# A change to a kernel

A Trainium2 kernel in raw Bass for eight cores. Each change is traced through the code before it is run; then its result is given, and at the end why.

## The inputs

From the reference program:

~~~python
D_MODEL = 1024
BATCH = 8
SEQ = 4096
DEPTH = 1
ATTN_WIDTH = D_MODEL // 2
HGRN_WIDTH = D_MODEL - ATTN_WIDTH
MIX_WIDTH = ATTN_WIDTH + HGRN_WIDTH
ATTN_HEAD_DIM = 64
ATTN_HEADS = ATTN_WIDTH // ATTN_HEAD_DIM
HGRN_EXPAND = 128
HGRN_HEADS = HGRN_WIDTH // HGRN_EXPAND
DILATED_PATTERNS = ((128, 1), (512, 4), (2048, 16))
ATTN_BLOCK = 128
ROPE_THETA = 500000.0
ROPE_DIMS = ATTN_HEAD_DIM // 4
HGRN_CHUNK = 64
NORM_EPS = 1e-6
IN_COLS = 4 * ATTN_WIDTH + 4 * HGRN_WIDTH
def setup_inputs(seed: int = 0) -> dict:
    key = jax.random.key(seed)
    ks = jax.random.split(key, 10)
    x = jax.random.normal(ks[0], (BATCH, SEQ, D_MODEL), jnp.float32)
    offset = jax.random.randint(ks[1], (BATCH, 1), 0, 4096, dtype=jnp.int32)
    positions = (offset + jnp.arange(SEQ, dtype=jnp.int32)[None, :]).astype(jnp.int32)
    w_in = jax.random.normal(ks[2], (DEPTH, D_MODEL, IN_COLS), jnp.float32) * D_MODEL ** -0.5
    w_out = jax.random.normal(ks[3], (DEPTH, MIX_WIDTH, D_MODEL), jnp.float32) * MIX_WIDTH ** -0.5
    mix_norm_w = 1.0 + 0.02 * jax.random.normal(ks[4], (DEPTH, D_MODEL), jnp.float32)
    attn_out_norm_w = 1.0 + 0.02 * jax.random.normal(ks[5], (DEPTH, ATTN_WIDTH), jnp.float32)
    hgrn_out_norm_w = 1.0 + 0.02 * jax.random.normal(ks[6], (DEPTH, HGRN_WIDTH), jnp.float32)
    hgrn_lb_raw = 0.1 * jax.random.normal(ks[7], (DEPTH + 1, HGRN_WIDTH), jnp.float32)
    final_norm_w = 1.0 + 0.02 * jax.random.normal(ks[8], (D_MODEL,), jnp.float32)
    return {"x": x, "positions": positions, "w_in": w_in, "w_out": w_out,
            "mix_norm_w": mix_norm_w, "attn_out_norm_w": attn_out_norm_w,
            "hgrn_out_norm_w": hgrn_out_norm_w, "hgrn_lb_raw": hgrn_lb_raw,
            "final_norm_w": final_norm_w}
~~~

## The kernel

This version passes the check below. Parts that the changes do not touch are left out, as marked.

~~~python
import contextlib
import numpy as np
import concourse.bass as bass
import concourse.mybir as mybir
from concourse.bass_utils import run_bass_kernel_spmd
F32 = mybir.dt.float32
BF16 = mybir.dt.bfloat16
I32 = mybir.dt.int32
AF = mybir.ActivationFunctionType
ALU = mybir.AluOpType
D = 1024
EPS = 1e-6
# ... lines 13 to 22 left out
C_AW = 8
# ... lines 24 to 34 left out
def _const_table():
    c = np.zeros((128, NCST), np.float32)
    p = np.arange(128)
    half = 8
# ... lines 39 to 52 left out
def build(S=4096):
# ... lines 54 to 56 left out
    x_d = nc.dram_tensor("x", [S, D], F32, kind="ExternalInput").ap()
    pos_d = nc.dram_tensor("pos", [128, S // 16], I32, kind="ExternalInput").ap()
    win_d = nc.dram_tensor("w_in", [D, 4096], F32, kind="ExternalInput").ap()
    wout_d = nc.dram_tensor("w_out", [D, D], F32, kind="ExternalInput").ap()
# ... lines 61 to 64 left out
    v_d = nc.dram_tensor("v_scr", [S, 768], BF16, kind="Internal").ap()
    sg_d = nc.dram_tensor("sg_scr", [4, 128, S], BF16, kind="Internal").ap()
    yh_d = nc.dram_tensor("yh_scr", [4, 128, S], BF16, kind="Internal").ap()
    cs_t = nc.dram_tensor("cs_scr", [2, 8, S], F32, kind="Internal")
    cs_d = cs_t.ap()
    x_v = x_d.rearrange("(n j p) d -> n p j d", j=4, p=128)
    out_v = out_d.rearrange("(n j p) d -> n p j d", j=4, p=128)
    win_v = win_d.rearrange("(dc p) c -> p dc c", p=128)
    wout_v = wout_d.rearrange("(mc p) c -> mc p c", p=128)
    yh_v = yh_d.rearrange("h p t -> p h t")
    rot_v = qk_d.rearrange("b (h e) t -> (b h) e t", h=2)
    c1, c2, c3 = _split_2pi()
    H4 = range(4)
    stack = contextlib.ExitStack()
    with stack:
        def sem(name):
            return stack.enter_context(nc.semaphore(name))
        def pool_of(st_):
            def sb(name, shape, dt):
                return st_.enter_context(nc.sbuf_tensor(name, list(shape), dt))
# ... lines 85 to 87 left out
        sb, _ = pool_of(stack)
        CST = sb("CST", [128, 32], F32)
# ... lines 90 to 92 left out
        sb, ps = pool_of(ph)
        KINDS = ("F", "Q", "V", "aq", "ak", "av", "G", "ag")
        WCOL = {"F": 2560, "Q": 2048, "V": 3072, "G": 3584, "aq": 0, "ak": 512, "av": 1024, "ag": 1536}
        W = {k: sb("W_" + k, [128, 8, 512], BF16) for k in KINDS}
# ... lines 97 to 132 left out
        Y1 = [sb(f"Y1_{h}", [128, 512], F32) for h in H4]
# ... lines 134 to 152 left out
        tpi = Y1[0].bitcast(I32)[:, 0:256]
        cosc, sinc = LNR[0][:, 0:256], LNR[1][:, 0:256]
        ph.close()
# ... lines 156 to 180 stand in the diff
        Rrb = sb("Rrb", [128, 512], F32)
        Y1b = sb("Y1b", [128, 512], F32)
        sgl = [sb(f"sgl{i}", [128, 512], BF16) for i in range(2)]
        yT = sb("yT", [128, 4, S], BF16)
        WO = sb("WO", [128, 8, 1024], BF16)
        wso = sb("wso", [128, 1024], F32)
        fnw = sb("fnw_sb", [128, D], F32)
        yhl = [sb(f"yhl{i}", [128, 4, 512], BF16) for i in range(2)]
# ... lines 189 to 193 left out
        pO = [ps(f"pO{i}", [128, 2, 512], F32) for i in range(2)]
        bs.close()
        NZ = 6
        cs = contextlib.ExitStack()
        sb, ps = pool_of(cs)
        zt = [sb(f"zt{i}", [128, 1024], F32) for i in range(NZ)]
# ... lines 200 to 220 left out
        s_xt = [sem(f"xt{j}") for j in H4]
# ... lines 222 to 251 left out
        s_sum = sem("sum")
# ... lines 253 to 267 left out
        s_RO = sem("RO")
        s_roo = sem("roo")
        s_AM = sem("AM")
# ... lines 271 to 278 stand in the diff
        s_mskD = sem("mskD")
        s_mskP = sem("mskP")
        s_pv = sem("pv")
        s_ev = sem("ev")
        s_sgl = [sem(f"sgl{i}") for i in range(2)]
        s_SQY = sem("SQY")
        s_pU = sem("pU")
        s_LNRb = sem("LNRb")
        s_Rrb = sem("Rrb")
        s_Y1b = sem("Y1b")
        s_yT = sem("yT")
        s_wso = sem("wso")
        s_WO = sem("WO")
        s_fnw = sem("fnw")
        s_yhl = [sem(f"yhl{i}") for i in range(2)]
        s_zt = [sem(f"zt{i}") for i in range(NZ)]
        s_pc = sem("pc")
# ... lines 296 to 300 left out
        s_out = [sem(f"out{i}") for i in range(NZ)]
# ... lines 302 to 306 left out
        for h in H4:
            SLOT["F", h] = 2 * h
            SLOT["Q", h] = 2 * h + 1
        for n, k in enumerate(("V", "aq", "ak", "av", "G", "ag")):
            for u in H4:
# ... lines 312 to 316 left out
        PIECES = [(k, m) for k in KINDS for m in H4]
# ... lines 318 to 322 left out
        def sp_p(e):
            e.dma_start(out=CST[:], in_=cst_d[:, 0:32]).then_inc(s_cst, 16)
# ... lines 325 to 417 left out
        def pe_p(e):
# ... lines 419 to 422 left out
            def proj(st, k, u, evicted):
# ... lines 424 to 432 left out
                for dc in range(8):
                    if k in ("V", "av"):
                        ins = e.matmul(out=pp[b][:], lhsT=act[:, dc, u * 128:(u + 1) * 128], rhs=W[k][:, dc, :], start=(dc == 0), stop=(dc == 7))
                    else:
                        ins = e.matmul(out=pp[b][:], lhsT=W[k][:, dc, u * 128:(u + 1) * 128], rhs=act[:, dc, :], start=(dc == 0), stop=(dc == 7))
                ins.then_inc(s_pj, 1)
            def x_tr(st, j):
# ... lines 440 to 443 left out
                for dc in range(8):
                    ins = e.transpose(out=ptr[:, dc * 128:(dc + 1) * 128], in_=hn[n % 2][:, dc * 128:(dc + 1) * 128], identity=identb[:])
# ... lines 446 to 454 left out
            def intra(st, h):
# ... lines 456 to 462 left out
                for a in range(0, 512, 128):
                    m, b = a + 64, a + 128
                    ins = e.matmul(out=pa[:, m:b], lhsT=kinv[i % 2][:, a:b], rhs=qdec[:, h, m:b], start=True, stop=True)
                ins.then_inc(s_pa, 1)
            def state_in(st, h):
# ... lines 468 to 472 left out
                for c in H4:
                    ins = e.matmul(out=pkv[:, c, :], lhsT=kT[i % 2][:, c, :], rhs=Vt[:, c, h * 128:(h + 1) * 128], start=True, stop=True)
                ins.then_inc(s_pkv, 1)
            def outputs(st, h):
# ... lines 477 to 482 left out
                for j in H4:
                    js = slice(j * 128, (j + 1) * 128)
                    e.matmul(out=po[b][:, js], lhsT=Vt[:, j, h * 128:(h + 1) * 128], rhs=attm[b][:, j, :], start=(j == 0), stop=False)
                    ins = e.matmul(out=po[b][:, js], lhsT=stB[b][:, j, :], rhs=qdec[:, h, js], start=False, stop=(j == 3))
# ... lines 487 to 554 left out
        def act_p(e):
# ... lines 556 to 592 left out
            def weights(n):
                k, m = PIECES[n]
                e.wait_ge(s_wst[n % NW], 16 * (n // NW + 1))
                e.activation(out=W[k][:, 2 * m + 1, :], in_=wst[n % NW][:, 1, :], func=AF.Copy, scale=CST[:, C_G + 2 * m + 1:C_G + 2 * m + 2]).then_inc(s_WA, 1)
            def state_b(st, h):
# ... lines 598 to 601 left out
                for c in H4:
                    if c:
                        e.wait_ge(s_U, 4 * i + c)
                    src = stC[:, h, :] if c == 0 else stS[i % 2][:, c - 1, :]
                    e.activation(out=stB[i % 2][:, c, :], in_=src, func=AF.Copy, scale=gt[:, h, c:c + 1]).then_inc(s_stB, 1)
# ... lines 607 to 618 left out
            def values_a(st, j):
# ... lines 620 to 625 left out
                dst = bass.AP(vst[n % 2], 0, [[768, 128], [192, 4], [128, 2], [1, 64]])
                e.activation(out=dst, in_=t.rearrange("p (c h e) -> p c h e", c=4, h=2), func=AF.Copy).then_inc(s_vst, 1)
            def first_keys_queries():
                for b in range(2):
                    e.wait_ge(s_qo[b], 16 * NST)
                    e.wait_ge(s_ko[b], 16 * NST)
                    e.wait_ge(s_vo[b], 16 * NST)
# ... lines 633 to 644 stand in the diff
                    e.wait_ge(s_E1, i - 2)
                    e.wait_ge(s_Mt, 2 * (i - 2))
                e.wait_ge(s_TH, i + 1)
                e.activation(out=CUM[i % 3][:], in_=TH[:, h, :], func=AF.Ln, scale=lbA[:, h:h + 1], bias=lbB[:, h:h + 1]).then_inc(s_LF, 1)
            def decays(st, h):
# ... lines 650 to 653 left out
                e.activation(out=E2[i % 2][:], in_=CUM[i % 3][:], func=AF.Exp, scale=-1.0, bias=lnA[:, h:h + 1]).then_inc(s_E2, 1)
# ... lines 655 to 668 left out
            def square(st, h):
# ... lines 670 to 673 left out
                e.activation(out=SQ[:], in_=po[i % 2][:], func=AF.Square).then_inc(s_SQ, 1)
            def norm(st, h):
# ... lines 676 to 681 left out
                e.activation(out=LNR[i % 2][:], in_=pa[:], func=AF.Ln, scale=1.0 / 128, bias=eps_ap).then_inc(s_LNR, 1)
                e.wait_ge(s_LNR, i + 1)
                e.activation(out=LNR[i % 2][:], in_=LNR[i % 2][:], func=AF.Exp, scale=-0.5).then_inc(s_Rr, 1)
            e.wait_ge(s_tmp4, 1)
            e.activation(out=tmp4b[:], in_=tmp4[:], func=AF.Tanh, scale=0.5).then_inc(s_tmp4b, 1)
# ... lines 687 to 771 left out
        def dve_p(e):
# ... lines 773 to 814 left out
            def values(st, j):
                n = 4 * st + j
                e.wait_ge(s_pj, gidx(st, "V", j) + 1)
                if st:
                    e.wait_ge(s_po, 4 * st)
                e.tensor_copy(out=Vt[:, j, :], in_=bank_of(st, "V", j)[:]).then_inc(s_Vt, 1)
# ... lines 821 to 858 left out
            def states(st, h):
# ... lines 860 to 864 left out
                for c in H4:
                    src = stC[:, h, :] if c == 0 else stS[i % 2][:, c - 1, :]
                    dst = stC[:, h, :] if c == 3 else stS[i % 2][:, c, :]
# ... lines 868 to 876 left out
            def scale(st, h):
# ... lines 878 to 957 left out
        def pool_p(e):
# ... lines 959 to 962 left out
            def state_b(st, h):
# ... lines 964 to 967 left out
                for c in H4:
                    src = stC[:, h, :] if c == 0 else stS[i % 2][:, c - 1, :]
# ... lines 970 to 981 left out
            def gated(st, h):
# ... lines 983 to 987 left out
                e.tensor_tensor(out=yh[i % 2][:], in0=Y1[h][:], in1=SG[:, h, :], op=ALU.mult).then_inc(s_yh, 1)
            def rotate(st):
# ... lines 990 to 995 left out
                e.tensor_tensor(out=ra, in0=RT1[:], in1=COS, op=ALU.mult).then_inc(s_rab, 1)
                e.tensor_tensor(out=rb, in0=RT2[:], in1=SIN, op=ALU.mult).then_inc(s_rab, 1)
# ... lines 998 to 1000 left out
                e.tensor_tensor(out=ra, in0=RT2[:], in1=COS, op=ALU.mult).then_inc(s_rab, 1)
                e.tensor_tensor(out=rb, in0=RT1[:], in1=SIN, op=ALU.mult).then_inc(s_rab, 1)
                e.wait_ge(s_rab, n + 4)
                e.tensor_tensor(out=RO2[:], in0=ra, in1=rb, op=ALU.add).then_inc(s_RO, 1)
            for n, (t, val) in enumerate(((stC, 0.0), (attm[0], 0.0), (attm[1], 0.0), (vst[0], 1.0), (vst[1], 1.0))):
# ... lines 1006 to 1010 left out
            for st in range(NST):
# ... lines 1012 to 1021 left out
                else:
                    for h in H4:
# ... lines 1024 to 1030 left out
                for h in H4:
                    gated(st, h)
            e.wait_ge(s_yh, 4 * NST)
# ... lines 1034 to 1054 stand in the diff
            return slice(s0, s0 + d * 127 + 1, d)
        def queries(b, d, r, j, nb):
            s0 = r + d * 128 * j - b * HB
            return slice(s0, s0 + d * (128 * nb - 1) + 1, d)
        def score_blocks(g):
# ... lines 1060 to 1144 stand in the diff
            if units[g][1] == "a":
                n_d += 1
                msk_of[g] = (s_mskD, n_d)
# ... lines 1148 to 1154 stand in the diff
            seen[prob(g).name] = g
        ADD_LAG, SQ_LAG, SUM_LAG, Y_LAG = LAG + 1, LAG + 2, LAG + 3, LAG + 5
        NSTEP = NU + Y_LAG + 1
# ... lines 1158 to 1164 stand in the diff
        def pair(step):
            return [g for g in (step, step + 1) if g < NU]
        def pair_sums_at(step, lag):
            return sums_at(step, lag) + sums_at(step + 1, lag)
        for step in range(0, NSTEP, 2):
            for g in pair(step):
# ... lines 1171 to 1173 left out
            for n in pair_sums_at(step, SUM_LAG):
# ... lines 1175 to 1177 left out
        def load_kq(e, s):
            b, c = divmod(s, 4)
# ... lines 1180 to 1199 stand in the diff
            stage_wait(e, 1, "sp")
            def gates(n):
                s, st = divmod(n, 4)
                b, c = divmod(s, 4)
                t0 = b * HB + st * 512
# ... lines 1205 to 1236 stand in the diff
            e.wait_ge(s_U, 16 * NST)
            e.wait_ge(s_Y1, 4 * NST)
            def scores(g):
                s = units[g][0]
# ... lines 1241 to 1245 left out
                for ks, qs, col, w in score_blocks(g):
                    for hh in range(2):
                        hp = slice(hh * 64, (hh + 1) * 64)
                        ins = e.matmul(out=t[:, hh, col:col + w], lhsT=kTb[s % 2][hp, ks], rhs=qTb[s % 2][hp, qs], start=True, stop=True)
# ... lines 1250 to 1268 stand in the diff
            def norm_sums(n):
                rg = ring_of_sum[n]
                e.wait_ge(*ring_free[rg - 2])
                e.wait_ge(s_SQY, 2 * n + 2)
                t = psc[rg % 2][:, 0, :]
                e.matmul(out=t[0:64], lhsT=onesb[:, 0:64], rhs=SQX[:], start=True, stop=True)
                e.matmul(out=t[64:128], lhsT=onesb[:, 0:64], rhs=SQY[:], start=True, stop=True).then_inc(s_pU, 1)
            for step in range(0, NSTEP, 2):
                for g in pair(step):
                    scores(g)
                for g in (step - LAG, step - LAG + 1):
                    if 0 <= g < NU and has_values(g):
                        values(g)
                for n in pair_sums_at(step, SUM_LAG):
# ... lines 1283 to 1285 left out
        def act_b(e):
            def unit(g):
                e.wait_ge(s_sc, g + 1)
                if prob_prev[g] is not None:
# ... lines 1290 to 1297 stand in the diff
                    e.wait_ge(s_scx, 4)
                    stage_wait(e, 1, "act")
                e.activation(out=SQX[:], in_=accF[n % 2][:, 0, :], func=AF.Square, scale=scx[:, 0:1]).then_inc(s_SQY, 1)
                e.activation(out=SQY[:], in_=accF[n % 2][:, 1, :], func=AF.Square, scale=scx[:, 1:2]).then_inc(s_SQY, 1)
            def rsqrt(n):
                e.wait_ge(s_pU, n + 1)
                if n:
                    e.wait_ge(s_Rrb, n)
                e.activation(out=LNRb[:], in_=psc[ring_of_sum[n] % 2][:, 0, :], func=AF.Ln, scale=1.0 / 64).then_inc(s_LNRb, 1)
                e.wait_ge(s_LNRb, n + 1)
                if n:
                    e.wait_ge(s_Y1b, 2 * n)
                e.activation(out=Rrb[:], in_=LNRb[:], func=AF.Exp, scale=-0.5).then_inc(s_Rrb, 1)
            for step in range(0, NSTEP, 2):
                for g in pair(step):
                    unit(g)
                for n in pair_sums_at(step, SQ_LAG):
                    squares(n)
                for n in pair_sums_at(step, SUM_LAG):
# ... lines 1317 to 1319 left out
        def dve_b(e):
            e.wait_ge(s_pj, gidx(NST - 1, "av", 3) + 1)
            e.wait_ge(s_AM, 16)
            for hh in range(2):
                for r in H4:
                    e.tensor_copy(out=mska[0][:, hh, r, :], in_=AM[:, 128:256])
                    ins = e.tensor_copy(out=mska[1][:, hh, r, :], in_=AM[:, (r % 2) * 128:(r % 2) * 128 + 128])
            ins.then_inc(s_mska, 1)
            e.wait_ge(s_mska, 1)
            def mask(g):
                s, kind, n, k = units[g]
                t = prob(g)[:].rearrange("p h q -> p (h q)")
                e.wait_ge(s_exp, g + 1)
# ... lines 1333 to 1352 stand in the diff
                if n:
                    e.wait_ge(s_yT, n)
                else:
                    stage_wait(e, 1, "dve")
                for hh in range(2):
                    hp = slice(hh * 64, (hh + 1) * 64)
                    e.scalar_tensor_tensor(out=Y1b[hp, :], in0=accF[n % 2][hp, hh, :], scalar=CST[hp, C_AW + c:C_AW + c + 1], in1=Rrb[hp, :], op0=ALU.mult, op1=ALU.mult).then_inc(s_Y1b, 1)
            def gate(n):
                s, st = divmod(n, 4)
                b, c = divmod(s, 4)
                t0 = b * HB + st * 512
                e.wait_ge(s_Y1b, 2 * n + 2)
                e.wait_ge(s_sgl[n % 2], 16 * (n // 2 + 1))
                e.tensor_tensor(out=yT[:, c, t0:t0 + 512], in0=Y1b[:], in1=sgl[n % 2][:], op=ALU.mult).then_inc(s_yT, 1)
            def out_weights(m):
                e.wait_ge(s_wso, 16 * (m + 1))
                e.tensor_copy(out=WO[:, m, :], in_=wso[:]).then_inc(s_WO, 1)
            for step in range(NSTEP):
                if step < NU and units[step][1] == "a":
                    mask(step)
                g = step - ADD_LAG
                if g in closes:
                    evict(g)
                for n in sums_at(step, Y_LAG):
# ... lines 1377 to 1383 stand in the diff
        def pool_b(e):
            e.wait_ge(s_pj, gidx(NST - 1, "av", 3) + 1)
            se = float(np.sqrt(EPS))
            for n, (half, col, val) in enumerate(((0, 0, 1.0), (64, 0, se), (0, 1, se), (64, 1, 1.0))):
                if n:
                    e.wait_ge(s_scx, n)
                e.memset(ap=scx[half:half + 64, col:col + 1], constant=val).then_inc(s_scx, 1)
            def mask(g):
# ... lines 1392 to 1406 stand in the diff
                        ins = e.affine_select(out=after, in_=after, pattern=[[0, 2], [0, nafter], [-1, 128]], compare_op=ALU.is_ge, fill=0.0, base=0, channel_multiplier=1)
                ins.then_inc(s_mskP, 1)
            e.wait_ge(s_scx, 4)
            for step in range(NU):
                if units[step][1] != "a":
                    mask(step)
# ... lines 1413 to 1440 stand in the diff
            stage_wait(e, 2, "pe")
            e.wait_ge(s_WO, 8)
            for n in range(NT):
                st, j = divmod(n, 4)
                e.wait_ge(s_yhl[st % 2], 16 * (st // 2 + 1))
                for dh in range(2):
# ... lines 1447 to 1449 left out
                    cols = slice(dh * 512, (dh + 1) * 512)
                    for c in H4:
                        e.matmul(out=pc[i % 8][:], lhsT=yT[:, c, n * 128:(n + 1) * 128], rhs=WO[:, c, cols], start=(c == 0), stop=False)
                    for h in H4:
                        ins = e.matmul(out=pc[i % 8][:], lhsT=yhl[st % 2][:, h, j * 128:(j + 1) * 128], rhs=WO[:, 4 + h, cols], start=False, stop=(h == 3))
                    ins.then_inc(s_pc, 1)
        def act_c(e):
            stage_wait(e, 2, "act")
            for n in range(NT):
# ... lines 1459 to 1464 left out
                e.activation(out=junkc[:], in_=zt[n % NZ][:], func=AF.Square, accum_out=ssc[:, k:k + 1]).then_inc(s_ssc, 1)
# ... lines 1466 to 1468 left out
                e.activation(out=lnrc[:, k:k + 1], in_=ssc[:, k:k + 1], func=AF.Ln, scale=1.0 / D, bias=eps_ap).then_inc(s_lnrc, 1)
# ... lines 1470 to 1472 left out
                e.activation(out=rstdc[:, k:k + 1], in_=lnrc[:, k:k + 1], func=AF.Exp, scale=-0.5).then_inc(s_rstdc, 1)
        def dve_c(e):
            stage_wait(e, 2, "dve")
            e.wait_ge(s_fnw, 16)
            def normed(n):
                z = zt[n % NZ]
                e.wait_ge(s_rstdc, n + 1)
                e.wait_ge(s_zadd, 2 * n + 2)
                e.scalar_tensor_tensor(out=z[:], in0=z[:], scalar=rstdc[:, n % 2:n % 2 + 1], in1=fnw[:], op0=ALU.mult, op1=ALU.mult).then_inc(s_zn, 1)
            for n in range(NT):
                z = zt[n % NZ]
                e.wait_ge(s_zt[n % NZ], 16 * (n // NZ + 1))
                for dh in range(2):
                    i = 2 * n + dh
                    cols = slice(dh * 512, (dh + 1) * 512)
                    e.wait_ge(s_pc, i + 1)
# ... lines 1489 to 1492 left out
        with nc.Block() as block:
            @block.tensor
            def _(e):
# ... lines 1496 to 1499 left out
            def _(e):
# ... lines 1501 to 1504 left out
            def _(e):
# ... lines 1506 to 1509 left out
            def _(e):
# ... lines 1511 to 1513 left out
            def _(e):
# ... lines 1515 to 1518 left out
def prep_core_inputs(inputs, b, S=4096):
# ... lines 1520 to 1536 left out
def kernel(x, positions, w_in, w_out, mix_norm_w, attn_out_norm_w, hgrn_out_norm_w, hgrn_lb_raw, final_norm_w):
# ... lines 1538 to 1540 left out
    B, S, _ = np.asarray(x).shape
    if S not in _NC_CACHE:
# ... lines 1543 to 1545 left out
    res = run_bass_kernel_spmd(nc, in_maps, core_ids=list(range(B)))
    return np.stack([np.asarray(r["out"], np.float32) for r in res.results], axis=0)
~~~

## The check

Each version is built for the chip and then run in the instruction-level simulator with its race detector on. The run must end, and the outputs must be finite and agree with the reference within bounds. A version can fail by a data race, a semaphore race, a deadlock, NaN or inf, wrong values, a read of memory that it has not written, or a refusal by the build. The simulator fills memory that was never written with NaN and refuses most reads of bytes that still belong to an earlier tile.

## Change 1, to the kernel above

~~~diff
--- before.py
+++ after.py
@@ -156,25 +156,23 @@
         LAG = 4
         bs = contextlib.ExitStack()
         sb, ps = pool_of(bs)
-        kTb, qTb, V4, V1 = [None] * 2, [None] * 2, [None] * 2, [None] * 2
-        def stretch_tiles(i):
+        kTb, qTb = [None] * 2, [None] * 2
+        def keys_queries(i):
             kTb[i] = sb(f"kTb{i}", [128, S], BF16)
             qTb[i] = sb(f"qTb{i}", [128, S // 2], BF16)
-            V4[i] = sb(f"V4_{i}", [128, 4, 5, 192], BF16)
-            V1[i] = sb(f"V1_{i}", [128, 17, 192], BF16)
-        stretch_tiles(0)
-        V16 = sb("V16", [128, 16, 2, 192], BF16)
+        keys_queries(0)
+        V16 = sb("V16", [128, 4, 4, 2, 192], BF16)
+        V4 = sb("V4", [128, 4, 5, 192], BF16)
+        V1 = [sb(f"V1_{i}", [128, 9, 192], BF16) for i in range(2)]
         AM = sb("AM", [128, 256], F32)
         mska = [sb(f"mska{b}", [128, 2, 4, 128], BF16) for b in range(2)]
         scx = sb("scx", [128, 2], F32)
-        Pa = [sb(f"Pa{i}", [128, 2, 512], BF16) for i in range(5)]
-        Pp4 = sb("Pp4", [128, 2, 512], BF16)
+        Pc = [sb(f"Pc{i}", [128, 2, 512], BF16) for i in range(7)]
+        P1 = [sb(f"P1_{i}", [128, 2, 512], BF16) for i in range(6)]
         Pp1 = sb("Pp1", [128, 2, 128], BF16)
-        P4 = [sb(f"P4_{i}", [128, 2, 512], BF16) for i in range(6)]
-        P1 = [sb(f"P1_{i}", [128, 2, 512], BF16) for i in range(6)]
+        acc = [sb(f"acc{i}", [128, 2, S // 2], F32) for i in range(2)]
         accF = [sb(f"accF{i}", [128, 2, 512], F32) for i in range(2)]
-        acc = sb("acc16", [128, 2, S // 2], F32)
-        stretch_tiles(1)
+        keys_queries(1)
         SQX = sb("SQX", [128, 512], BF16)
         SQY = sb("SQY", [128, 512], BF16)
         LNRb = sb("LNRb", [128, 512], F32)
@@ -271,8 +269,8 @@
         s_mska = sem("mska")
         s_scx = sem("scx")
         s_kq = [sem(f"kq{i}") for i in range(2)]
-        s_V16 = sem("V16")
-        s_V4 = [sem(f"V4_{i}") for i in range(2)]
+        s_V16 = [sem(f"V16_{r}") for r in range(4)]
+        s_V4 = [sem(f"V4_{r}") for r in range(4)]
         s_V1 = [sem(f"V1_{i}") for i in range(2)]
         s_sc = sem("sc")
         s_exp = sem("exp")
@@ -633,12 +631,15 @@
                 e.wait_ge(s_roo, 16 * NST)
                 e.wait_ge(s_pj, gidx(NST - 1, "V", 3) + 1)
                 load_kq(e, 0)
-                load_v4(e, 0)
+                for r in H4:
+                    load_v16(e, 0, r)
             def first_values():
                 e.wait_ge(s_pj, gidx(NST - 1, "ak", 3) + 1)
                 e.dma_start(out=AM[:], in_=cst_d[:, C_AMASK:C_AMASK + 256]).then_inc(s_AM, 16)
-                load_v16(e, 0)
-                load_v1(e, 0)
+                for r in H4:
+                    load_v4(e, 0, r)
+                load_v1(e, 0, 0)
+                load_v1(e, 0, 1)
             def log_f(st, h):
                 i = 4 * st + h
                 if i >= 3:
@@ -1034,21 +1035,26 @@
             e.nop().then_inc(s_end["pool"], 1)
         HB = S // 2
         units = []
-        for s in range(8):
-            b, c = divmod(s, 4)
-            for n in range(4 if b == 0 else 8):
-                units.append((s, "a", n, 0))
-            if b:
-                units.append((s, "p4", 4, 0))
-                units.append((s, "p1", 4, 0))
-            for st in range(4 * b, 4 * b + 4):
-                for kind in ("d4", "d1"):
-                    for k in range(2):
-                        units.append((s, kind, st, k))
+        last_of = {}
+        for s in range(9):
+            for r in H4:
+                if s < 8:
+                    if s < 4:
+                        units += [(s, "a", r, 0), (s, "d4", r, 0), (s, "d4", r, 1)]
+                    else:
+                        units += [(s, "a", r, 0), (s, "d4", r, 0), (s, "a", r, 1), (s, "d4", r, 1)]
+                    last_of[s, "C", r] = len(units) - 1
+                if s and r < 2:
+                    units += [(s - 1, "d1", 2 + r, 0), (s - 1, "d1", 2 + r, 1)]
+                    last_of[s - 1, "D", 2 + r] = len(units) - 1
+            if s < 8:
+                if s >= 4:
+                    units.append((s, "p1", 0, 0))
+                for st in range(2):
+                    units += [(s, "d1", st, 0), (s, "d1", st, 1)]
+                    last_of[s, "D", st] = len(units) - 1
         NU = len(units)
         at = {u: g for g, u in enumerate(units)}
-        last_of = {u[0]: g for g, u in enumerate(units)}
-        last_a = {u[0]: g for g, u in enumerate(units) if u[1] == "a"}
         NSUM = 32
         def keys(d, r, j):
             s0 = r + d * 128 * j
@@ -1060,85 +1066,89 @@
             s, kind, n, k = units[g]
             b = s // 4
             if kind == "a" and b == 0:
-                return [(keys(16, 4 * n + i, 0), queries(0, 16, 4 * n + i, 0, 1), i * 128, 128) for i in H4]
+                return [(keys(16, n + 4 * i, 0), queries(0, 16, n + 4 * i, 0, 1), i * 128, 128) for i in H4]
             if kind == "a":
-                return [(keys(16, 2 * n + i, kb), queries(1, 16, 2 * n + i, 1, 1), (2 * i + kb) * 128, 128) for i in range(2) for kb in range(2)]
-            if kind == "p4":
-                return [(keys(4, r, 3), queries(1, 4, r, 4, 1), r * 128, 128) for r in H4]
+                return [(keys(16, n + 4 * (2 * k + i), kb), queries(1, 16, n + 4 * (2 * k + i), 1, 1), (2 * i + kb) * 128, 128) for i in range(2) for kb in range(2)]
             if kind == "p1":
                 return [(keys(1, 0, 15), queries(1, 1, 0, 16, 1), 0, 128)]
+            if kind == "d4" and b == 0:
+                return [(keys(4, n, j), queries(0, 4, n, j, 2 if j < 3 else 1), (j % 2) * 256, 256 if j < 3 else 128) for j in (2 * k, 2 * k + 1)]
+            if kind == "d4" and k == 0:
+                return [(keys(4, n, 4), queries(1, 4, n, 4, 2), 0, 256), (keys(4, n, 7), queries(1, 4, n, 7, 1), 256, 128), (keys(4, n, 3), queries(1, 4, n, 4, 1), 384, 128)]
             if kind == "d4":
-                nb = 2 if n % 4 < 3 else 1
-                return [(keys(4, 2 * k + i, n), queries(b, 4, 2 * k + i, n, nb), i * 256, nb * 128) for i in range(2)]
+                return [(keys(4, n, j), queries(1, 4, n, j, 2), (j - 5) * 256, 256) for j in (5, 6)]
             res = []
             for i in range(2):
-                j = 4 * n + 2 * k + i
+                j = 16 * b + 4 * n + 2 * k + i
                 nb = 2 if j % 16 < 15 else 1
                 res.append((keys(1, 0, j), queries(b, 1, 0, j, nb), i * 256, nb * 128))
             return res
         def cols_of(t, g):
-            bl = score_blocks(g)
-            if bl[0][3] == 128 and len(bl) == 2:
-                return t.rearrange("p h (k q) -> p h k q", k=2)[:, :, :, 0:128]
-            return t[:, :, 0:bl[-1][2] + bl[-1][3]]
+            return t[:, :, 0:max(col + w for _, _, col, w in score_blocks(g))]
+        ring_index = {}
+        for u in units:
+            if u[1] in ("a", "d4"):
+                ring_index[u] = sum(v[1] in ("a", "d4") for v in ring_index)
+            elif u[1] == "d1":
+                ring_index[u] = sum(v[1] == "d1" for v in ring_index)
         def prob(g):
-            s, kind, n, k = units[g]
-            if kind == "a":
-                return Pa[(4 * s + n if s < 4 else 8 * s - 16 + n) % 5]
-            if kind == "p4":
-                return Pp4
+            kind = units[g][1]
             if kind == "p1":
                 return Pp1
-            return (P4 if kind == "d4" else P1)[((4 * s + n % 4) % 3) * 2 + k]
+            return P1[ring_index[units[g]] % 6] if kind == "d1" else Pc[ring_index[units[g]] % 7]
         def pieces(g):
             s, kind, n, k = units[g]
             b = s // 4
             res = []
             if kind == "a" and b == 0:
                 for i in H4:
-                    res.append((g, i * 128, 128, slice(i * 128, (i + 1) * 128), 16, (4 * n + i, 0)))
+                    res.append((g, i * 128, 128, slice(i, 512, 4), V16[:, n, i, 0]))
             elif kind == "a":
                 for i in range(2):
-                    o = (n % 2) * 256 + i * 128
                     for kb in range(2):
-                        res.append((g, (2 * i + kb) * 128, 128, slice(o, o + 128), 16, (2 * n + i, kb)))
+                        res.append((g, (2 * i + kb) * 128, 128, slice(2 * k + i, 512, 4), V16[:, n, 2 * k + i, kb]))
+            elif kind == "d4" and b == 0:
+                for j in (2 * k, 2 * k + 1):
+                    w = 256 if j < 3 else 128
+                    res.append((g, (j % 2) * 256, w, slice(j * 128, j * 128 + w), V4[:, n, j]))
+            elif kind == "d4" and k == 0:
+                res.append((g, 0, 256, slice(0, 256), V4[:, n, 1]))
+                res.append((g, 256, 128, slice(384, 512), V4[:, n, 4]))
+                res.append((g, 384, 128, slice(0, 128), V4[:, n, 0]))
             elif kind == "d4":
-                for i in range(2):
-                    r = 2 * k + i
-                    o = slice(r, 512, 4)
-                    if n % 4:
-                        res.append((at[s, "d4", n - 1, k], i * 256 + 128, 128, o, 4, (r, n - 1 - 3 * b)))
-                    elif b:
-                        res.append((at[s, "p4", 4, 0], r * 128, 128, o, 4, (r, 0)))
-                    res.append((g, i * 256, 128, o, 4, (r, n - 3 * b)))
+                for j in range(2):
+                    res.append((g, j * 256, 256, slice(j * 256 + 128 * (1 - j), j * 256 + 128 * (1 - j) + 256), V4[:, n, 2 + j]))
             elif kind == "d1":
-                j = 4 * n + 2 * k - 15 * b
-                if k == 0 and n % 4:
-                    res.append((at[s, "d1", n - 1, 1], 384, 128, slice(0, 128), 1, (j - 1,)))
+                def block(j):
+                    return v1_block(b, n // 2, j)
+                j = 4 * n + 2 * k
+                if k == 0 and n:
+                    res.append((at[s, "d1", n - 1, 1], 384, 128, slice(0, 128), block(j - 1)))
                 elif k == 0 and b:
-                    res.append((at[s, "p1", 4, 0], 0, 128, slice(0, 128), 1, (0,)))
-                res.append((g, 0, 256, slice(k * 256, k * 256 + 256), 1, (j,)))
+                    res.append((at[s, "p1", 0, 0], 0, 128, slice(0, 128), block(-1)))
+                res.append((g, 0, 256, slice(k * 256, k * 256 + 256), block(j)))
                 if k == 0:
-                    res.append((g, 256, 256, slice(128, 384), 1, (j + 1,)))
+                    res.append((g, 256, 256, slice(128, 384), block(j + 1)))
                 else:
-                    res.append((g, 256, 128, slice(384, 512), 1, (j + 1,)))
+                    res.append((g, 256, 128, slice(384, 512), block(j + 1)))
             return res
-        def group_of(g):
+        def v1_block(b, half, j):
+            return V1[half][:, j + b if half == 0 else j - 7, :]
+        def queries_of(g):
             s, kind, n, k = units[g]
-            if kind == "a":
-                return s * 8 + (n if s < 4 else n // 2)
-            return s * 8 + 4 + n % 4
+            return (s, "D" if kind == "d1" else "C", n)
         def has_values(g):
-            return units[g][1] not in ("p4", "p1")
-        opens, closes, pv_after, last_use, msk_of = set(), set(), {}, {}, {}
+            return units[g][1] != "p1"
+        opens, closes, pv_after, last_use, msk_of, group = set(), set(), {}, {}, {}, {}
         n_pv = n_d = n_p = 0
-        seen = {}
         for g in range(NU):
             if has_values(g):
                 n_pv += 1
-                if group_of(g) not in seen:
+                if queries_of(g) not in group:
+                    group[queries_of(g)] = len(group)
                     opens.add(g)
-                seen[group_of(g)] = g
+                if g == last_of[queries_of(g)]:
+                    closes.add(g)
                 for piece in pieces(g):
                     last_use[piece[0]] = n_pv
             pv_after[g] = n_pv
@@ -1148,7 +1158,6 @@
             else:
                 n_p += 1
                 msk_of[g] = (s_mskP, n_p)
-        closes = set(seen.values())
         prob_prev, seen = {}, {}
         for g in range(NU):
             prob_prev[g] = seen.get(prob(g).name)
@@ -1158,7 +1167,7 @@
         def sums_at(step, lag):
             g = step - lag
             if 0 <= g < NU and units[g][1] == "d1" and units[g][3] == 1:
-                return [units[g][0] * 4 + units[g][2] % 4]
+                return [units[g][0] * 4 + units[g][2]]
             return []
         ring_of_unit, ring_of_sum, ring_free = {}, {}, {}
         n_ring = 0
@@ -1180,20 +1189,20 @@
             i = s % 2
             e.dma_start(out=kTb[i][:, 0:HB * (b + 1)], in_=qk_d[4 + c][:, 0:HB * (b + 1)]).then_inc(s_kq[i], 16)
             e.dma_start(out=qTb[i][:], in_=qk_d[c][:, HB * b:HB * (b + 1)]).then_inc(s_kq[i], 16)
-        def load_v16(e, s):
+        def load_v16(e, s, r):
             b, c = divmod(s, 4)
-            src = v_d.rearrange("(j p r) f -> p r j f", r=16, p=128)[:, :, :, c * 192:(c + 1) * 192]
+            src = v_d.rearrange("(j p i r) f -> p r i j f", r=4, i=4, p=128)[:, r, :, :, c * 192:(c + 1) * 192]
             for j in range(b + 1):
-                e.dma_start(out=V16[:, :, j, :], in_=src[:, :, j, :]).then_inc(s_V16, 16)
-        def load_v4(e, s):
+                e.dma_start(out=V16[:, r, :, j, :], in_=src[:, :, j, :]).then_inc(s_V16[r], 16)
+        def load_v4(e, s, r):
             b, c = divmod(s, 4)
-            src = v_d.rearrange("(j p r) f -> p r j f", r=4, p=128)[:, :, 3 * b:4 + 4 * b, c * 192:(c + 1) * 192]
-            for r in H4:
-                e.dma_start(out=V4[s % 2][:, r, 0:4 + b, :], in_=src[:, r]).then_inc(s_V4[s % 2], 16)
-        def load_v1(e, s):
+            src = v_d.rearrange("(j p r) f -> p r j f", r=4, p=128)[:, r, 3 * b:4 + 4 * b, c * 192:(c + 1) * 192]
+            e.dma_start(out=V4[:, r, 0:4 + b, :], in_=src).then_inc(s_V4[r], 16)
+        def load_v1(e, s, half):
             b, c = divmod(s, 4)
-            src = v_d.rearrange("(j p) f -> p j f", p=128)[:, 15 * b:16 + 16 * b, c * 192:(c + 1) * 192]
-            e.dma_start(out=V1[s % 2][:, 0:16 + b, :], in_=src).then_inc(s_V1[s % 2], 16)
+            j0, j1 = ((0, 8) if b == 0 else (15, 24)) if half == 0 else (16 * b + 7, 16 * b + 16)
+            src = v_d.rearrange("(j p) f -> p j f", p=128)[:, j0:j1, c * 192:(c + 1) * 192]
+            e.dma_start(out=V1[half][:, 0:j1 - j0, :], in_=src).then_inc(s_V1[half], 16)
         def v16_count(s):
             return 16 * (s + 1 if s < 4 else 4 + 2 * (s - 3))
         def sp_b(e):
@@ -1205,32 +1214,66 @@
                 if n >= 2:
                     e.wait_ge(s_yT, n - 1)
                 e.dma_start(out=sgl[n % 2][:], in_=sg_d[c][:, t0:t0 + 512]).then_inc(s_sgl[n % 2], 16)
+            def out_weights(m):
+                if m:
+                    e.wait_ge(s_WO, m)
+                e.dma_start(out=wso[:], in_=wout_v[m]).then_inc(s_wso, 16)
+            def next_values(s, r):
+                if s < 7:
+                    e.wait_ge(s_pv, pv_after[last_of[s, "C", r]])
+                    load_v16(e, s + 1, r)
+                    load_v4(e, s + 1, r)
             for b in range(3):
                 e.wait_ge(s_sgo[b], 16 * ((4 * NST + 2 - b) // 3))
             for b in range(2):
                 e.wait_ge(s_yho[b], 32 * NST)
+            load_kq(e, 1)
+            gates(0)
+            gates(1)
             for s in range(8):
-                if s < 7:
-                    if s:
-                        e.wait_ge(s_sc, last_of[s - 1] + 1)
-                        e.wait_ge(s_pv, pv_after[last_of[s - 1]])
-                    load_kq(e, s + 1)
-                    load_v4(e, s + 1)
-                    load_v1(e, s + 1)
-                gates(4 * s)
-                gates(4 * s + 1)
-                if s < 7:
-                    e.wait_ge(s_pv, pv_after[last_a[s]])
-                    load_v16(e, s + 1)
+                next_values(s, 0)
                 if s < 4:
-                    for m in (2 * s, 2 * s + 1):
-                        if m:
-                            e.wait_ge(s_WO, m)
-                        e.dma_start(out=wso[:], in_=wout_v[m]).then_inc(s_wso, 16)
+                    out_weights(2 * s)
                 if s == 4:
                     e.dma_start(out=fnw[:], in_=fnw_d).then_inc(s_fnw, 16)
-                gates(4 * s + 2)
-                gates(4 * s + 3)
+                next_values(s, 1)
+                if s:
+                    gates(4 * s - 2)
+                    gates(4 * s - 1)
+                    e.wait_ge(s_sc, last_of[s - 1, "D", 3] + 1)
+                    e.wait_ge(s_pv, pv_after[last_of[s - 1, "D", 3]])
+                    if s < 7:
+                        load_kq(e, s + 1)
+                    else:
+                        for st in range(2):
+                            load_yh(e, st)
+                        for n in range(3):
+                            load_x(e, n)
+                    load_v1(e, s, 1)
+                next_values(s, 2)
+                if s < 4:
+                    out_weights(2 * s + 1)
+                next_values(s, 3)
+                if s:
+                    gates(4 * s)
+                    gates(4 * s + 1)
+                if s < 7:
+                    e.wait_ge(s_pv, pv_after[last_of[s, "D", 1]])
+                    load_v1(e, s + 1, 0)
+                else:
+                    e.wait_ge(s_pv, pv_after[last_of[s, "C", 3]])
+                    for n in range(3, NZ):
+                        load_x(e, n)
+            gates(30)
+            gates(31)
+        def load_x(e, n):
+            if n >= NZ:
+                e.wait_ge(s_out[n % NZ], 16 * (n // NZ))
+            e.dma_start(out=zt[n % NZ][:], in_=x_v[n // 4][:, n % 4, :]).then_inc(s_zt[n % NZ], 16)
+        def load_yh(e, st):
+            if st >= 2:
+                e.wait_ge(s_pc, 8 * (st - 1))
+            e.dma_start(out=yhl[st % 2][:], in_=yh_v[:, :, st * 512:(st + 1) * 512]).then_inc(s_yhl[st % 2], 16)
         def pe_b(e):
             e.wait_ge(s_sgA, 4 * NST)
             e.wait_ge(s_LNR, 4 * NST)
@@ -1250,19 +1293,18 @@
                 ins.then_inc(s_sc, 1)
             def values(g):
                 s, kind, n, k = units[g]
-                G = group_of(g)
+                G = group[queries_of(g)]
                 if g in opens and G >= 2:
                     e.wait_ge(s_ev, G - 1)
                 if kind == "a":
-                    e.wait_ge(s_V16, v16_count(s))
+                    e.wait_ge(s_V16[n], v16_count(s))
                 elif kind == "d4":
-                    e.wait_ge(s_V4[s % 2], 64 * (s // 2 + 1))
+                    e.wait_ge(s_V4[n], 16 * (s + 1))
                 else:
-                    e.wait_ge(s_V1[s % 2], 16 * (s // 2 + 1))
+                    e.wait_ge(s_V1[n // 2], 16 * (s + 1))
                 e.wait_ge(*msk_of[g])
                 todo = pieces(g)
-                for n_, (gp, col, w, oc, dd, blk) in enumerate(todo):
-                    vb = V16[:, blk[0], blk[1], :] if dd == 16 else V4[s % 2][:, blk[0], blk[1], :] if dd == 4 else V1[s % 2][:, blk[0], :]
+                for n_, (gp, col, w, oc, vb) in enumerate(todo):
                     for hh in range(2):
                         ins = e.matmul(out=pO[G % 2][:, hh, oc], lhsT=vb[:, hh * 64:hh * 64 + 128], rhs=prob(gp)[:, hh, col:col + w], start=g in opens and n_ == 0, stop=g in closes and n_ + 1 == len(todo), skip_group_check=True)
                 ins.then_inc(s_pv, 1)
@@ -1290,8 +1332,7 @@
                     e.wait_ge(s_pv, last_use[prob_prev[g]])
                 e.activation(out=cols_of(prob(g)[:], g), in_=cols_of(psc[ring_of_unit[g] % 2][:], g), func=AF.Exp, scale=0.125).then_inc(s_exp, 1)
             def squares(n):
-                s, st = divmod(n, 4)
-                e.wait_ge(s_ev, s * 8 + 4 + st + 1)
+                e.wait_ge(s_ev, group[n // 4, "D", n % 4] + 1)
                 if n:
                     e.wait_ge(s_pU, n)
                 else:
@@ -1333,20 +1374,18 @@
                 e.tensor_tensor(out=t, in0=t, in1=mska[s // 4][:].rearrange("p h r q -> p (h r q)"), op=ALU.mult).then_inc(s_mskD, 1)
             def evict(g):
                 s, kind, n, k = units[g]
-                G = group_of(g)
+                G = group[queries_of(g)]
                 e.wait_ge(s_pv, pv_after[g])
-                if kind == "a":
-                    if s:
-                        e.wait_ge(s_ev, s * 8)
-                    r0 = 4 * (G % 8)
-                    dst = acc[:].rearrange("p h (i r) -> p h r i", r=16)[:, :, r0:r0 + 4, :]
-                    e.tensor_copy(out=dst, in_=pO[G % 2][:].rearrange("p h (r i) -> p h r i", r=4)).then_inc(s_ev, 1)
+                if kind == "d4":
+                    if s >= 2:
+                        e.wait_ge(s_ev, group[s - 2, "D", 3] + 1)
+                    e.tensor_copy(out=acc[s % 2][:, :, n::4], in_=pO[G % 2][:]).then_inc(s_ev, 1)
                 else:
-                    m = s * 4 + n % 4
-                    e.wait_ge(s_ev, s * 8 + 4)
+                    m = s * 4 + n
+                    e.wait_ge(s_ev, group[s, "C", 3] + 1)
                     if m >= 2:
                         e.wait_ge(s_Y1b, 2 * m - 2)
-                    e.tensor_tensor(out=accF[m % 2][:], in0=pO[G % 2][:], in1=acc[:, :, (n % 4) * 512:(n % 4) * 512 + 512], op=ALU.add).then_inc(s_ev, 1)
+                    e.tensor_tensor(out=accF[m % 2][:], in0=pO[G % 2][:], in1=acc[s % 2][:, :, n * 512:(n + 1) * 512], op=ALU.add).then_inc(s_ev, 1)
             def scale(n):
                 c = n // 4 % 4
                 e.wait_ge(s_Rrb, n + 1)
@@ -1377,7 +1416,7 @@
                     scale(n)
                     gate(n)
                 for m in range(8):
-                    if step == last_of[m // 2] - 6 + 6 * (m % 2):
+                    if step == (last_of[m // 2, "C", 3] if m % 2 == 0 else last_of[m // 2 + 1, "C", 0]):
                         out_weights(m)
             e.wait_ge(s_yT, NSUM)
             e.nop().then_inc(s_end["dve"], 1)
@@ -1392,15 +1431,12 @@
                 s, kind, n, k = units[g]
                 bl = score_blocks(g)
                 e.wait_ge(s_exp, g + 1)
-                if kind == "p4":
-                    t = prob(g)[:].rearrange("p h (r q) -> p (h r) q", r=4)
-                    ins = e.affine_select(out=t, in_=t, pattern=[[0, 8], [-1, 128]], compare_op=ALU.is_ge, fill=0.0, base=0, channel_multiplier=1)
-                elif kind == "p1":
+                if kind == "p1":
                     t = prob(g)[:]
                     ins = e.affine_select(out=t, in_=t, pattern=[[0, 2], [-1, 128]], compare_op=ALU.is_ge, fill=0.0, base=0, channel_multiplier=1)
                 else:
                     t = prob(g)[:].rearrange("p h (k s q) -> p h k s q", k=2, s=2)
-                    nafter = sum(x[3] == 256 for x in bl)
+                    nafter = 1 if cols_of(prob(g)[:], g).shape[2] < 512 else 2
                     same, after = t[:, :, :, 0, :], t[:, :, 0:nafter, 1, :]
                     ins = e.affine_select(out=same, in_=same, pattern=[[0, 2], [0, 2], [1, 128]], compare_op=ALU.is_ge, fill=0.0, base=0, channel_multiplier=-1)
                     if nafter:
@@ -1413,28 +1449,14 @@
             e.wait_ge(s_mskP, n_p)
             e.nop().then_inc(s_end["pool"], 1)
         def sp_c(e):
-            def load_x(n):
-                if n >= NZ:
-                    e.wait_ge(s_out[n % NZ], 16 * (n // NZ))
-                e.dma_start(out=zt[n % NZ][:], in_=x_v[n // 4][:, n % 4, :]).then_inc(s_zt[n % NZ], 16)
-            def load_yh(st):
-                if st >= 2:
-                    e.wait_ge(s_pc, 8 * (st - 1))
-                e.dma_start(out=yhl[st % 2][:], in_=yh_v[:, :, st * 512:(st + 1) * 512]).then_inc(s_yhl[st % 2], 16)
-            e.wait_ge(s_sc, last_of[6] + 1)
-            e.wait_ge(s_pv, pv_after[last_of[6]])
-            load_yh(0)
-            load_yh(1)
-            for n in range(NZ):
-                load_x(n)
             for n in range(NT):
                 e.wait_ge(s_zn, n + 1)
                 e.dma_start(out=out_v[n // 4][:, n % 4, :], in_=zt[n % NZ][:]).then_inc(s_out[n % NZ], 16)
                 if n % 4 == 3 and n // 4 + 2 < NST:
-                    load_yh(n // 4 + 2)
+                    load_yh(e, n // 4 + 2)
                 m = n + NZ - 2
                 if NZ <= m < NT:
-                    load_x(m)
+                    load_x(e, m)
             for k in range(NZ):
                 e.wait_ge(s_out[k], 16 * ((NT - 1 - k) // NZ + 1))
         def pe_c(e):
~~~

### Trace

1. Hunks in order.
- Tiles: `V16` becomes `[128,4,4,2,192]`, one `V4`, two half `V1` tiles of 9 blocks, `Pc` x7, `P1` x6, two `acc`; `Pa`, `P4`, `Pp4` go.
- Semaphores: `s_V16[r]`, `s_V4[r]`.
- ACT's early loads: `load_v16` per r after the V projection, then `load_v4` and `load_v1` after the `ak` projection.
- `units` is reordered: per stretch s, the d=16 and d=4 units per residue r (group "C"), with `d1` units (group "D") of n=2,3 delayed into the next stretch; `last_of` is re-keyed.
- `score_blocks`, `cols_of`, `prob`, `pieces`, groups, `sums_at`, loaders.
- `sp_b` reordered, the first `load_x`/`load_yh` calls moved into it.
- PE `values`, ACT `squares`, DVE `evict`, `out_weights` steps, Pool `mask`, `sp_c`.

2. Tiles. Do the early loads land on phase-one weights still in use? The W tiles take 8192 bytes each, in order F, Q, V, aq, ak. `kTb0`+`qTb0`+`V16` = 8192+4096+12288 = 24576, exactly F, Q, V, loaded after `gidx(NST - 1, "V", 3) + 1`. V4 (7680), V1 (6912) and AM (1024) end at 40192, under 40960, loaded after `ak`. The total is below the old one (two acc add 16384, while V4, V1 and the P tiles lose more). The placement of later phase-one tiles is left out, so overlap of `acc`/`accF` with them cannot be fully settled. C evictions follow `s_pv`, which follows Pool's `s_mskP`, so Pool's phase one is finished by then.

3. Loaders. Token index in `"(j p i r) f"` is 2048j+16p+4i+r; `keys(16, n + 4*i, j)` starts at n+4i+2048j with step 16. These agree. V1 for b=0: half 0 has blocks 0..7 and half 1 has 7..15, indexed `j - 7`. For b=1, half 0 holds 15..23 with `j + b`, so block -1 gives 0; half 1 holds 23..31, local 7 gives 0 and 15 gives 8. All are within 9.

4. Blocks and masks. b=1, `d4`, k=0: keys 4 with queries 4,5 at 0; keys 7 at 256; keys 3 with query block 4 at 384. Pieces use V4 index 1, 4, 0 (minus 3): consistent. In Pool's view the two "same" quarters are columns 0 and 256, the "after" quarters 128 and 384; `cols_of` is 512, so `nafter` = 2. For b=0, k=1 the width is 384 and `nafter` = 1. Does ACT read unwritten PSUM? Columns 0:384 are all written by the two matmuls. `acc[s % 2][:, :, n::4]` takes 512 columns of residue n, and the d=16 slice `slice(i, 512, 4)` puts query n+4i+16m at i+4m. Correct.

5. Unit numbers. Stretch 0 has 12+4 = 16 units; 1 to 3 have 12+4+4 = 20 each, sum 76; 4 to 7 have 16+4+1+4 = 25 each, sum 176; s=8 adds 4. NU = 180. Stretch 7 ends with D0 at 172,173 and D1 at 174,175. At s=8 no C unit is inserted, so D2 is 176,177 and D3 is 178,179.

6. Probability rings. Does slot reuse block? A Pc slot returns after 7 C units and is last used by its own values, which PE issues within 5 units. A P1 slot is also used by the next d1 unit: idx k+6 waits on values of idx k+1, five d1 units earlier at the tightest. PE issues those values right after the scores of that pair at latest, and they do not need the waiting exp. This closes.

7. PSUM groups. `if g in opens and G >= 2: e.wait_ge(s_ev, G - 1)`: group G-2 closes at least 3 units before G opens, since each group has at least 2 units. DVE evicts it at step h+2 for an opening h, while PE issues values(h) at step h+3 or h+4, after scores h+2. No cycle from that alone.

8. SP. `load_kq(e, s + 1)` overwrites buffer (s+1)%2 after D3 of s-1 has finished both scores and values. `load_v1(e, s, 1)` follows the same wait; `load_v1(e, s + 1, 0)` follows D1 of s. The early `load_x` writes zt0..2 over bytes 0..12288 (`kTb0`, `qTb0`), last used by s=6; zt3..5 cover V16 after C3 of s=7. Both have waits.

9. DVE's own order around `accF` and `Y1b`. The lags are `ADD_LAG` = 5 and `Y_LAG` = 9. In each step the loop runs `mask`, then `if g in closes: evict(g)`, then `for n in sums_at(step, Y_LAG)` with `scale(n)` and `gate(n)`. The D branch of `evict` has `if m >= 2: e.wait_ge(s_Y1b, 2 * m - 2)`. `scale(n)` adds 2 to `s_Y1b`, so the wait needs scale(m-2) done. It precedes the evict in DVE's program only if g_{m-2}+9 < g_m+5, that is g_m - g_{m-2} > 4. Does the new order keep that?
- First trips, s=0 and 1: D0 closes at 13, D1 at 15, D2 at 20, D3 at 25. m=2: 20-13 = 7; evict at step 25, scale(0) at 22. It holds. m=3: 25-15 = 10.
- Middle, s=4 to 5: C units lengthen the gaps; D0, D1, then C0 (4), D2 gives at least 8. It holds.
- Last, s=7: g_28 = 173, g_29 = 175, g_30 = 177, g_31 = 179. g_30 - g_28 = 4.

10. Following that last trip. At step 182, g = 177 is in `closes` and m = 7*4+2 = 30, so the wait is `s_Y1b` >= 58. The scales issued so far are those with closing unit +9 below 182, i.e. n ≤ 27, giving 56. scale(28) belongs to step 173+9 = 182, and it stands after `evict` in the same step. Only `scale` increments `s_Y1b`, and only on DVE. An engine's waits hold its later instructions in program order, so DVE waits for an increment it has yet to issue.

11. Could another path supply the two increments? `sums_at(182, Y_LAG)` gives g=173, unit (7,"d1",0,1), n=28; no earlier step emits it. The old order interleaved d4 pairs between d1 pairs, so closes were 4 units apart and m-2 was 8 back. Now s=8 has bare d1 pairs. The cycle is fixed by the program text and independent of timing.

12. Weighing. The addresses, masks, halves of V1 and load waits traced hold. The unsettled placement of left-out phase-one tiles is only a possibility. The self-wait of DVE at step 182 occurs on every schedule: 58 wanted, 56 reachable. The forecast is a deadlock, near the end of the attention phase.

Verdict before the run: it deadlocks (chance of passing: 3 in 100).

### Result

The version deadlocked.

~~~text
DeadlockException: Deadlock detected!
simulate(): machine quiescent with 5 timeline(s) still parked — deadlock:
  Core 0: DVE waits for an instruction of its own.
  Core 0: DVE is stuck at I-12243 (EventSemaphore, just before kernel.py:1388): Y1b (Sem211) is 56 and must be >= 58. DVE I-12247 (TensorScalarPtr, kernel.py:1398) would add 1, but comes 4 instructions after this wait, on the same engine; 7 more instructions would add to it.
  Core 0: SP is stuck at I-14472 (EventSemaphore, just before kernel.py:1216): yT (Sem212) is 28 and must be >= 29. DVE I-12251 (TensorTensor, kernel.py:1405) would add 1, but comes 8 instructions after I-12243, where DVE is stuck; 3 more instructions would add to it.
  Core 0: ACT is stuck at I-9872 (EventSemaphore, just before kernel.py:1341): ev (Sem204) is 62 and must be >= 63. DVE I-12244 (TensorTensor, kernel.py:1388) would add 1, but comes 1 instruction after I-12243, where DVE is stuck; 1 more instruction would add to it.
  Core 0: PE is stuck at I-6790 (EventSemaphore, just before kernel.py:1316): SQY (Sem207) is 60 and must be >= 62. ACT I-9874 (Activation, kernel.py:1341) would add 1, but comes 2 instructions after I-9872, where ACT is stuck; 3 more instructions would add to it.
  Core 0: PL is stuck at I-14624 (EventSemaphore): barrier_Pool_Activation_PE_DVE_SP_gather (Sem96) is 0 and must be >= 4. ACT I-14615 (Drain, just after kernel.py:1495) would add 1, but comes 345 instructions after I-9872, where ACT is stuck; 3 more instructions would add to it.
~~~

## Trying a fix

Steps 9 and 10 found it: DVE's wait in `evict` at 1388, `Y1b` 56 against 58, precedes `scale(28)` at 1398. The repair tried here puts `scale(m-2)` ahead of `evict(m)`. Swapping the calls also covers step 184, m=31, needing `scale(29)`, and keeps the unit order.

~~~diff
--- before.py
+++ after.py
@@ -1410,10 +1410,10 @@
                 if step < NU and units[step][1] == "a":
                     mask(step)
+                for n in sums_at(step, Y_LAG):
+                    scale(n)
+                    gate(n)
                 g = step - ADD_LAG
                 if g in closes:
                     evict(g)
-                for n in sums_at(step, Y_LAG):
-                    scale(n)
-                    gate(n)
                 for m in range(8):
                     if step == (last_of[m // 2, "C", 3] if m % 2 == 0 else last_of[m // 2 + 1, "C", 0]):
~~~

At step 182 `scale(28)` now raises `Y1b` to 58 before `evict(177)` waits. It needs `rsqrt(28)`, which ACT issues at step 180 after `squares(29)`, and that needs only the eviction of step 180. Step 184 closes the same way. Every wait and count stays. The risk is a second fault hidden so far: a race over left-out phase-one tiles, or one in the last phase's early loads. That is possible but less likely than a pass. Chance of passing: 84 in 100.

The patched version passed the check.

The run confirms the cause and the new call order; the patched version was not run on a chip. The patch cures the fault, with every wait and buffer kept. It adds an order: an eviction now also waits behind `scale` and `gate` of its step, even where it needs neither. The forecast's "needs only the eviction of step 180" is false: `squares` also has `e.wait_ge(s_pU, n)`. That ACT calls `rsqrt` at step 180 rests on left-out lines.

## Why change 1 failed

The rule that decides the case is that an engine cannot pass its own wait. It comes from the code and the message; the Trainium skill's TensorE page calls DVE strict FIFO. A chip would hang too (not run).

Before the change the same wait was safe because `d4` pairs stood between the `d1` pairs, so the sum that it needs had closed at least 8 units back.

The trace in hindsight. The forecast was right, and steps 9 to 11 decided it. Recounted: units 16, then 20 three times, 25 four times and 4 give 180; the first trips 20-13 = 7 and 25-15 = 10 hold, and 177-173 = 4 fails, as 179-175 = 4 would next.

Step 2 left open the placement of phase-one tiles, which rests on left-out lines. Steps 6 and 7 close only as far as the left-out ring waits allow. The patched version keeps the change's unit order and layout whole and passes, so the simulator found no fault there.

To carry over. When work units are reordered under fixed software-pipeline lags, recompute for every buffer-reuse wait whose increment the waiting engine itself issues, the final drain included, whether that increment comes earlier in its program than the wait. Test the tightest spacing, not only the first and middle trips.
